# A change to a kernel

A Trainium2 kernel in Tile. Each change is traced through the code before it is run; then its result is given, and at the end why.

## The inputs

From the reference program:

~~~python
D_MODEL = 1024
BATCH = 1
SEQ = 2048
DEPTH = 1
D_MIX = D_MODEL
HEAD_DIM = 64
N_Q_HEADS = 8
N_KV_HEADS = 2
Q_PER_KV = N_Q_HEADS // N_KV_HEADS
D_ATTN = N_Q_HEADS * HEAD_DIM
D_CONV = D_MIX - D_ATTN
CONV_WIDTH = 31
WINDOW = 128
BLOCK = 128
N_BUCKETS = 32
MAX_EXACT = N_BUCKETS // 2
MAX_DISTANCE = 128
D_FF = int(math.ceil(8 * D_MODEL / 3 / 256) * 256)
EPS = 1e-6
D_Q = N_Q_HEADS * HEAD_DIM
D_KV = N_KV_HEADS * HEAD_DIM
D_IN = D_Q + 2 * D_KV + 2 * D_CONV
kernel_name = "hymba_conformer_swa_sink_hybrid"
_drawn_inputs = setup_inputs
def setup_inputs(seed: int = 0) -> dict:
    key = jax.random.key(seed)
    ks = jax.random.split(key, 20)
    f = jnp.float32
    nrm = lambda k, shp, sc: jax.random.normal(k, shp, f) * sc
    gain = lambda k, n: 1.0 + 0.05 * jax.random.normal(k, (n,), f)
    return {
        "x": jax.random.normal(ks[0], (BATCH, SEQ, D_MODEL), f),
        "mix_pre_g": gain(ks[1], D_MODEL),
        "mix_post_g": gain(ks[2], D_MODEL),
        "ffn_pre_g": gain(ks[3], D_MODEL),
        "ffn_post_g": gain(ks[4], D_MODEL),
        "w_in": nrm(ks[5], (D_MODEL, D_IN), D_MODEL ** -0.5),
        "conv_dw": nrm(ks[6], (CONV_WIDTH, D_CONV), CONV_WIDTH ** -0.5),
        "conv_dw_b": nrm(ks[7], (D_CONV,), 0.02),
        "conv_ln_g": gain(ks[8], D_CONV),
        "conv_ln_b": nrm(ks[9], (D_CONV,), 0.02),
        "w_conv_pw": nrm(ks[10], (D_CONV, D_CONV), D_CONV ** -0.5),
        "attn_sinks": nrm(ks[11], (N_Q_HEADS,), 0.5),
        "rel_bias": nrm(ks[12], (N_BUCKETS, N_Q_HEADS), 0.5),
        "w_out": nrm(ks[13], (D_MIX, D_MODEL), D_MIX ** -0.5),
        "w_gate": nrm(ks[14], (D_MODEL, D_FF), D_MODEL ** -0.5),
        "w_up": nrm(ks[15], (D_MODEL, D_FF), D_MODEL ** -0.5),
        "w_down": nrm(ks[16], (D_FF, D_MODEL), D_FF ** -0.5),
    }
def setup_inputs(seed=0):
    import zlib
    import numpy as np
    out = dict(_drawn_inputs(seed))
    spreads = {}
    factors = {'conv_ln_b': 3.676, 'attn_sinks': 8.0}
    for name, (base, spread) in spreads.items():
        noise = np.random.default_rng([zlib.crc32(name.encode()), seed]).standard_normal(out[name].shape)
        drawn = base * np.exp(spread * noise) if base else spread * noise
        out[name] = __import__('jax').numpy.asarray(drawn.astype(out[name].dtype))
    for name, factor in factors.items():
        out[name] = (out[name] * factor).astype(out[name].dtype)
    return out
~~~

## The kernel

This version passes the check below. Parts that the changes do not touch are left out, as marked.

~~~python
import math
from contextlib import ExitStack
import numpy as np
import concourse.bacc as bacc
import concourse.bass as bass
import concourse.tile as tile
from concourse import bass_utils, mybir
from concourse._compat import with_exitstack
from concourse.masks import make_identity
F32 = mybir.dt.float32
F32R = mybir.dt.float32r
BF16 = mybir.dt.bfloat16
I8 = mybir.dt.int8
I32 = mybir.dt.int32
AF = mybir.ActivationFunctionType
ALU = mybir.AluOpType
PSUM = bass.MemoryType.PSUM
DRAM = bass.MemoryType.DRAM
S = 2048
D = 1024
DFF = 2816
P = 128
T = 512
NT = S // T
KC = D // P
NF = DFF // P
TAPS = 31
HALO = TAPS - 1
EPS = 1e-6
NEG = -1e30
@with_exitstack
def layer_kernel(ctx, tc, x, xT, cols, rows, sinks, relb, onehot, w_in, w_pw, w_out, w_gate, w_up, w_down, out):
    nc = tc.nc
    ctx.enter_context(nc.allow_non_contiguous_dma(reason="broadcast and skewed constant loads"))
    cst = ctx.enter_context(tc.tile_pool(name="cst", bufs=1))
    sb = ctx.enter_context(tc.tile_pool(name="sb", bufs=1))
    ps = ctx.enter_context(tc.tile_pool(name="ps", bufs=1, space=PSUM))
    dr = ctx.enter_context(tc.tile_pool(name="dr", bufs=1, space=DRAM))
    uid = [0]
    lab = ["X0"]
    def nm(s):
        uid[0] += 1
        return f"{s}@{lab[0]}_{uid[0]}"
    BUFS = dict(x=4, p=4, wx=1, gb=2, hl=8, ql=4, chl=5, mid=4, mb=2, fa=4, at=2, fc=3, glu=2, yt=1, raw=2, w=6, vd=2)
    def t_(tag, shape, dt=F32):
        return sb.tile(list(shape), dt, tag=tag, name=nm(tag), bufs=BUFS[tag])
    def f4(tag, shape=(P, D)):
        return t_(tag, shape)
    def f2(tag, shape=(P, T)):
        return t_(tag, shape)
    def hl(tag):
        return t_(tag, (P, 2, T), F32R)
    def sm(n, dt=F32):
        kind = "A" if lab[0][0] == "G" else lab[0][0]
        return sb.tile([P, 8], dt, tag="sm" + kind, name=nm("sm"), bufs={"C": 8, "W": 4}.get(kind, 16))[:, 0:n]
    def bank(tag, bufs):
        return ps.tile([P, T], F32, tag=tag, name=nm(tag), bufs=bufs)
    mm = lambda: bank("mm", 4)
    tr = lambda: bank("tr", 3)
    ct = lambda: bank("ct", 1)
    act = nc.scalar.activation
    paced = [False]
    pace = {"main": None, "tied": None}
    def dve(op):
        def emit(*args, **kw):
            r = op(*args, **kw)
            if not paced[0]:
                pace["main"] = r.ins
            elif pace["main"] is not None and pace["main"] is not pace["tied"]:
                tc.add_manual_dep(
                    r.ins,
# ... lines 72 to 77 left out
        return emit
    stt = dve(nc.vector.scalar_tensor_tensor)
    vtt = dve(nc.vector.tensor_tensor)
    vts = dve(nc.vector.tensor_scalar)
    ptt = nc.gpsimd.tensor_tensor
    inlane = [False]
    lead_pe = [None]
    def mat(*args, **kw):
        r = nc.tensor.matmul(*args, **kw)
        if not inlane[0]:
            lead_pe[0] = r
        return r
    def tied(r):
        if lead_pe[0] is not None and lead_pe[0] is not r:
            after_first(lead_pe[0], r)
        return r
    later = []
    def defer(n, emit):
        later.append([n, emit])
    def run_later():
        for item in later:
            item[0] -= 1
        while later and later[0][0] <= 0:
            later.pop(0)[1]()
    def split_w(raw, tag, low=None, made=False, on_pool=True):
        w = tag if not isinstance(tag, str) else hl(tag)
        if made:
            nc.sync.dma_start(w[:, 1].bitcast(F32), low)
        act(w[:, 0], raw, AF.Copy)
        if not made:
            (ptt if on_pool else vtt)(w[:, 1], raw, w[:, 0].bitcast(F32), ALU.subtract)
            if low is not None:
                (nc.gpsimd if on_pool else nc.sync).dma_start(low, w[:, 1].bitcast(F32))
        return w
    def weight(src, low, made, raw=None, on_pool=True):
        if raw is None:
            raw = t_("raw", (P, 2, T))
            nc.sync.dma_start(raw, src)
        return [split_w(raw[:, n], "w", low[n], made, on_pool) for n in range(2)]
    def kweight(u, made, raw=None):
        hs = weight(w_in[u].rearrange("p (a b) -> p a b", a=2), lo_in[u], made, raw, u < TAPS0)
        return [(hs[k // 4][:, 0, (k % 4) * P : (k % 4 + 1) * P], hs[k // 4][:, 1, (k % 4) * P : (k % 4 + 1) * P]) for k in range(KC)]
    def rsqrt(ssq, n, mean_over, beside_taps=True):
        v = sm(n)
        y = sm(n)
        t = sm(n)
        vts(v, ssq, 1.0 / mean_over, EPS, ALU.mult, ALU.add)
        vts(y.bitcast(I32), v.bitcast(I32), 1, None, ALU.logical_shift_right)
        vts(y.bitcast(I32), y.bitcast(I32), -1, 0x5F3759DF, ALU.mult, ALU.add)
        for _ in range(3):
            if beside_taps:
                ptt(t, y, y, ALU.mult)
                ptt(t, t, v, ALU.mult)
                nc.gpsimd.tensor_scalar(t, t, -0.5, 1.5, ALU.mult, ALU.add)
                ptt(y, t, y, ALU.mult)
            else:
                vtt(t, y, y, ALU.mult)
                stt(t, v, -0.5, t, ALU.mult, ALU.mult)
                stt(y, t, 1.5, y, ALU.add, ALU.mult)
        return y
    def rsqrt_one(a, b):
        v, y, w, vs = (sm(1) for _ in range(4))
        stt(v, a, EPS, b, ALU.add, ALU.add)
        vts(y.bitcast(I32), v.bitcast(I32), 1, None, ALU.logical_shift_right)
        vts(y.bitcast(I32), y.bitcast(I32), -1, 0x5F3759DF, ALU.mult, ALU.add)
        vts(vs, v, -(2.0**-13), None, ALU.mult)
        for f, d in ((v, -3.0), (v, -12.0), (vs, 3 * 2.0**-5)):
            stt(w, y, f, y, ALU.mult, ALU.mult)
            stt(y, w, d, y, ALU.add, ALU.mult)
        return y
    def after_first(first, r):
        tc.add_manual_dep(
            r.ins,
            first.ins.name,
            mybir.DependencyInfo(mybir.DependencyClass.NoSync, mybir.DependencyReason.DATA),
            reason="order",
        )
    def three(o, pairs, first=True, last=True):
        n = 3 * len(pairs)
        i = 0
        for (sh, sl), (mh, ml) in pairs:
            for a, b in ((sh, mh), (sh, ml), (sl, mh)):
                mat(o, a, b, start=first and i == 0, stop=last and i == n - 1)
                i += 1
    lo_in = dr.tile([2 * KC - 2, 2, P, T], F32, name="lo_in")
    lo_out = dr.tile([2, KC, P, T], F32, name="lo_out")
    ident = cst.tile([P, P], F32, name="ident")
    make_identity(nc, ident)
    NCOL = cols.shape[1]
    colt = cst.tile([P, NCOL], F32, name="colt")
    nc.sync.dma_start(colt, cols)
    w0 = t_("raw", (P, 2, T))
    x0 = []
    for i in range(4):
        xt = f4("x", (P, 2, T))
        for j in range(2):
            if i == 0:
                nc.sync.dma_start(w0[:, j], w_in[0, :, j * T : (j + 1) * T])
            nc.sync.dma_start(xt[:, j], xT[2 * i + j, :, 0:T])
        x0.append(xt)
    ones = cst.tile([P, 1], F32, name="ones")
    nc.vector.memset(ones, 1.0)
    g_pre = colt[:, 0:8]
    g_ffn = colt[:, 8:16]
    dwb = colt[:, 16:20]
    ln_g = colt[:, 20:24]
    ln_b = colt[:, 24:28]
    dw = colt[:, 28 : 28 + 4 * TAPS].rearrange("p (c j) -> p c j", c=4)
    dwh = dw
    vts(dwh, dw, 0.5, None, ALU.mult)
    lnh = cst.tile([P, 8], F32, name="lnh")
    vts(lnh, colt[:, 20:28], 0.5, None, ALU.mult)
    snk = cst.tile([P, 8], F32, name="snk")
    nc.sync.dma_start(snk, sinks.partition_broadcast(P))
    nsnk = cst.tile([P, 8], F32, name="nsnk")
    vts(nsnk, snk, -1.0, None, ALU.mult)
    mixT = dr.tile([KC, P, S], F32, name="mixT")
    h_scr = dr.tile([S, D], F32, name="h_scr")
    w_join = dr.tile([4, P, D], F32, name="w_join")
    neg = cst.tile([P, 1], F32, name="neg")
    nc.vector.memset(neg, NEG)
    upper = cst.tile([P, P], I8, name="upper")
    nc.vector.memset(upper, 0)
    nc.gpsimd.affine_select(
        out=upper, in_=upper, compare_op=ALU.is_ge, fill=1.0, base=0, pattern=[[-1, P]], channel_multiplier=1
    )
    kz = cst.tile([P, 2, P + T], F32R, name="kz")
    nc.gpsimd.memset(kz[:, :, 0:P].bitcast(F32), 0.0)
    junk = cst.tile([P, D], BF16, name="junk")
    vtok = cst.tile([P, 5, P], F32, name="vtok")
    glu_scr = dr.tile([4, P, S], F32, name="glu_scr")
    hn_scr = dr.tile([S, D], F32, name="hn_scr")
    y_scr = dr.tile([4, P, S], F32, name="y_scr")
    qs = {}
    started = set()
    def load_x(t):
        lab[0] = f"A{t}"
        xs = []
        for i in range(4):
            xt = f4("x", (P, 2, T))
            nc.sync.dma_start(xt, xT[2 * i : 2 * i + 2, :, t * T : (t + 1) * T].rearrange("c p t -> p c t"))
            xs.append(xt)
        started.add(f"x{t}")
        return [xs]
    rn = {}
    def row_norms(ts, tag):
        lab[0] = f"A{ts[0]}"
        n = 4 * len(ts)
        ssq = sm(n)
        for i in range(n):
            xt = f4(tag)
            r0 = ts[0] * T + i * P
            nc.sync.dma_start(xt, x[r0 : r0 + P])
            act(junk, xt, AF.Square, accum_out=ssq[:, i : i + 1])
        r = rsqrt(ssq, n, D)
        for j, t in enumerate(ts):
            rn[t] = r[:, 4 * j : 4 * j + 4]
    def sum_squares(t, xs):
        lab[0] = f"A{t}"
        acc = f2("gb")
        for i in range(4):
            sq = f4("wx", (P, 2, T))
            act(sq, xs[i], AF.Square)
            for j in range(2):
                if i == 0 and j == 0:
                    continue
                vtt(acc, sq[:, 0] if i == 0 else acc, sq[:, j], ALU.add)
        return acc
    def norm_x(t, xs, acc):
        lab[0] = f"A{t}"
        bank_of = mm if t else ct
        if t:
            r = acc
        else:
            o = bank_of()
            for s in range(4):
                mat(o[:, s : s + 1], acc[:, s * P : (s + 1) * P], ones, start=True, stop=True)
            r = rsqrt(o[:, 0:4], 4, D, False)
        dg = f2("gb")
        for s in range(4):
            vts(dg[:, s * P : (s + 1) * P], ident, 0.0, r[:, s : s + 1], ALU.mult, ALU.add)
# ... lines 259 to 261 left out
        for s in range(4):
            nc.tensor.transpose(o[:, s * P : (s + 1) * P], dg[:, s * P : (s + 1) * P], ident)
        rb = f2("gb")
        act(rb, o, AF.Copy)
        yield rb
    def split_x(t, xs, rb, ks):
        lab[0] = f"A{t}"
        hn = []
        for k in ks:
            xk = xs[k // 2][:, k % 2]
            hk = hl(TGA[t][k])
            if rb is None:
                act(hk[:, 0], xk, AF.Copy, scale=g_pre[:, k : k + 1])
                stt(hk[:, 1], xk, g_pre[:, k : k + 1], hk[:, 0].bitcast(F32), ALU.mult, ALU.subtract)
            else:
                stt(xk, xk, g_pre[:, k : k + 1], rb, ALU.mult, ALU.mult)
                act(hk[:, 0], xk, AF.Copy)
                vtt(hk[:, 1], xk, hk[:, 0].bitcast(F32), ALU.subtract)
            hn.append(hk)
        return hn
    def stage_a(t, hn, before_kv, hooks, post=None):
        L = f"A{t}"
# ... lines 284 to 286 left out
        def proj(u):
            w = kweight(u, t > 0, raw0.pop() if raw0 else None)
            o = mm()
            for k in range(KC):
                three(o, [(w[k], (hn[k][:, 0], hn[k][:, 1]))], k == 0, k == KC - 1)
                for _ in range(FILL[k] if t == u == 0 else 0):
                    mat(warm[:, 0:P], ident, ident, start=True, stop=True)
            return o
        def step(u):
            if u in hooks:
                hooks[u]()
            lab[0] = L
        def glu(c, og, oa):
            lab[0] = L
            th = f2("fa")
            if post:
                vtt(th, og, rb, ALU.mult)
                act(th, th, AF.Tanh, scale=0.5)
            else:
                act(th, og, AF.Tanh, scale=0.5)
            if oa is None:
                oa = yield th
            g = f2("fa")
            stt(g, th, 1.0, oa, ALU.add, ALU.mult)
            if post:
                (ptt if 2 * c < TAPS0 else vtt)(g, g, rb, ALU.mult)
            nc.sync.dma_start(glu_scr[c, :, t * T : (t + 1) * T], g)
            started.add(f"g{t}{c}")
            yield
        for c in range(4):
            og = proj(2 * c)
            if post and c == 0:
                yield 5.2
                step(0)
                late = og, proj(1)
                next(post)
                yield 5.2
                step(1)
                continue
            if post and c == 1:
                rb = next(post)
                next(glu(0, *late))
            half = glu(c, og, None)
            next(half)
            yield 5.2
            step(2 * c)
            half.send(proj(2 * c + 1))
            yield 5.2
            step(2 * c + 1)
        before_kv()
        lab[0] = L
        ok = proj(8)
        if t:
            act(kz[:, :, 0:P], kz[:, :, T : T + P].bitcast(F32), AF.Copy)
        if post:
            kt = f2("fa")
            vtt(kt, ok, rb, ALU.mult)
            ok = kt
        act(kz[:, 0, P:], ok, AF.Copy)
        vtt(kz[:, 1, P:], ok, kz[:, 0, P:].bitcast(F32), ALU.subtract)
        yield 5.2
        step(8)
        ov = proj(9)
        vt = f2("fa")
        if post:
            vtt(vt, ov, rb, ALU.mult)
        else:
            act(vt, ov, AF.Copy)
        yield 5.2
        step(9)
        q = []
        for i in range(4):
            oq = proj(10 + i)
            if i == 0:
                pv = mm()
                for s in range(4):
                    nc.tensor.transpose(pv[:, s * P : (s + 1) * P], vt[:, s * P : (s + 1) * P], ident)
                if t:
                    nc.vector.tensor_copy(vtok[:, 0], vtok[:, 4])
                nc.vector.tensor_copy(vtok[:, 1:5].rearrange("p a b -> p (a b)"), pv)
            qi = hl("ql")
            if post:
                qt = f2("fa")
                stt(qt, oq, 0.125, rb, ALU.mult, ALU.mult)
                act(qi[:, 0], qt, AF.Copy)
                vtt(qi[:, 1], qt, qi[:, 0].bitcast(F32), ALU.subtract)
            else:
                act(qi[:, 0], oq, AF.Copy, scale=0.125)
                stt(qi[:, 1], oq, 0.125, qi[:, 0].bitcast(F32), ALU.mult, ALU.subtract)
            q.append(qi)
            yield 5.2
            step(10 + i)
        qs[t] = q
    def stage_b(t):
        L = f"B{t}"
        q = qs[t]
        def front(b):
            lab[0] = L
            first = t == 0 and b == 0
            tok = slice(b * P, (b + 1) * P)
            win = slice(b * P, b * P + 256)
            mx = sm(8)
            pr = f4("p", (P, 8, P))
            for ip in range(2):
                os = [tr().rearrange("p (j k) -> p j k", j=2) for _ in range(2)]
                lead = []
                for j in range(2):
                    i = 2 * ip + j
                    for n, (a, k) in enumerate(((0, 0), (0, 1), (1, 0))):
                        for g in (1, 0):
                            sl = slice(64 * g, 64 * g + 64)
                            r = mat(os[g][:, j], q[i][sl, a, tok], kz[sl, k, win], start=n == 0, stop=n == 2)
                            if lead:
                                after_first(lead[-1], r)
                            if len(lead) < 2:
                                lead.append(r)
                for g in range(2):
                    prev = neg.unsqueeze(2).to_broadcast([P, 2, P]) if first else os[g][:, :, 0:P]
                    nc.vector.copy_predicated(os[g][:, :, P:], upper.unsqueeze(1).to_broadcast([P, 2, P]), prev)
                    for j in range(2):
                        h = 4 * g + 2 * ip + j
                        nc.vector.tensor_tensor_reduce(
                            out=pr[:, h],
                            in0=os[g][:, j, P:],
                            in1=bias[0][:, h],
                            op0=ALU.add,
                            op1=ALU.max,
                            scale=1.0,
                            scalar=NEG,
                            accum_out=mx[:, h : h + 1],
                        )
                yield 1.3
                lab[0] = L
            negm = sm(8)
            stt(negm, mx, -1.0, nsnk, ALU.mult, ALU.min)
            es = sm(8)
            vtt(es, negm, snk, ALU.add)
            act(es, es, AF.Exp)
            den = sm(8)
            for h in range(8):
                act(pr[:, h], pr[:, h], AF.Exp, bias=negm[:, h : h + 1], accum_out=den[:, h : h + 1])
            vtt(den, den, es, ALU.add)
            rd = sm(8)
            nc.vector.reciprocal(rd, den)
            live[b] = pr, rd
            yield YC
        def back(b):
# ... lines 434 to 436 left out
            if not first:
                lab[0] = L
                vd = t_("vd", (P, P))
                vtt(vd, vtok[:, b], vtok[:, b + 1], ALU.subtract)
            for g in range(2):
                lab[0] = L
                hs = slice(4 * g, 4 * g + 4)
                vtt(pr[:, hs], pr[:, hs], rd[:, hs].unsqueeze(2).to_broadcast([P, 4, P]), ALU.mult)
                pg = f4("p", (P, 2, T))
# ... lines 446 to 449 left out
                if not first:
                    nc.gpsimd.affine_select(
                        out=pg[:, 0].rearrange("p (i q) -> p i q", q=P),
                        in_=pg[:, 1].rearrange("p (i q) -> p i q", q=P),
# ... lines 454 to 458 left out
                    )
                pt.append(pg)
                yield 0.9
            yield YP
            lab[0] = L
            o = tr()
            lead = None
            for kb in (1,) if first else (1, 0):
                for g in (1, 0):
                    sl = slice(64 * g, 64 * g + 64)
                    r = mat(o[sl], vtok[:, b + 1, sl] if kb else vd[:, sl], pt[g][:, kb], start=kb == 1, stop=first or kb == 0)
                    if lead is None:
                        lead = r
                    else:
                        after_first(lead, r)
            at = f2("at")
            act(at, o, AF.Copy)
            c0 = t * T + b * P
            nc.scalar.dma_start(
                mixT[0:4, :, c0 : c0 + P].rearrange("c p t -> p c t"), at.rearrange("p (c t) -> p c t", c=4)
            )
            yield 1.8
        live = {}
# ... lines 482 to 488 left out
    def conv_in(t, c):
        g = t_("glu", (P, 576))[:, 0 : HALO + T]
        if t == 0:
            nc.vector.memset(g[:, 0:HALO], 0.0)
            nc.sync.dma_start(g[:, HALO:], glu_scr[c, :, 0:T])
        else:
            nc.sync.dma_start(g, glu_scr[c, :, t * T - HALO : (t + 1) * T])
        y = f2("fc")
        vts(y, g[:, 0:T], dwh[:, c, 0:1], dwb[:, c : c + 1], ALU.mult, ALU.add)
        return g, y
    def turner(yt, ycs):
        def turn(c):
            b = ct()
            for s in range(4):
                nc.tensor.transpose(b[:, s * P : (s + 1) * P], ycs[c][:, s * P : (s + 1) * P], ident)
            act(yt[:, :, c * P : (c + 1) * P], b.rearrange("p (s c) -> p s c", c=P), AF.Copy)
        return turn
    def stage_taps(t):
        L = f"C{t}"
# ... lines 508 to 518 left out
    def stage_tail(t):
        L = f"C{t}"
        lab[0] = L
        yt = t_("yt", (P, 4, 4 * P))
# ... lines 523 to 532 left out
    def conv_tail(t, yt):
        L = f"C{t}"
# ... lines 535 to 590 left out
    def stage_x():
        lab[0] = "X0"
        rel = cst.tile([32, 8], F32, name="rel")
        nc.sync.dma_start(rel, relb)
        oh = f2("fa", (P, 2 * P))
        nc.sync.dma_start(oh[0:32], onehot)
        pb = tr()
        mat(pb[0:8, 0 : 2 * P], rel, oh[0:32], start=True, stop=True)
        bs = f2("fa", (P, 2 * P))
        nc.vector.tensor_copy(bs[0:8], pb[0:8, 0 : 2 * P])
        b_scr = dr.tile([8, 2 * P], F32, name="b_scr")
        nc.sync.dma_start(b_scr, bs[0:8])
        yield 8
        lab[0] = "X0"
        flip = f2("fa", (P, P))
        nc.gpsimd.memset(flip, 0.0)
        nc.gpsimd.affine_select(
            out=flip, in_=flip, compare_op=ALU.not_equal, fill=1.0, base=1 - P, pattern=[[1, P]], channel_multiplier=1
        )
        up = t_("mb", (P, 8, P))
        nc.sync.dma_start(up, bass.AP(tensor=b_scr.tensor, offset=b_scr.offset, ap=[[1, P], [2 * P, 8], [1, P]]))
        yield 8
        lab[0] = "X0"
        t = t_("mb", (P, 8, P))
        for n in range(2):
            o = tr()
            mat(o, flip, up[:, 4 * n : 4 * n + 4].rearrange("p h k -> p (h k)"), start=True, stop=True)
            nc.vector.tensor_copy(t[:, 4 * n : 4 * n + 4].rearrange("p h k -> p (h k)"), o)
        bias.append(t)
        yield 0.1
    def ss(s):
        return slice((s % 4) * P, (s % 4 + 1) * P)
    def block_half(acc, units, n, first, L, bank_of, s0=0):
        cs = slice(n * T, (n + 1) * T)
        for i in range(len(acc)):
            s = i + s0
            lab[0] = L
            o = bank_of()
            three(o, [((a[s // 4][:, 0, ss(s)], a[s // 4][:, 1, ss(s)]), (w[:, 0], w[:, 1])) for a, w in units])
            if first:
                act(acc[i][:, cs], o, AF.Copy)
            else:
                vtt(acc[i][:, cs], acc[i][:, cs], o, ALU.add)
            yield 0.65 * len(units)
    def load_gb(row):
        gb = []
        for n in range(2):
            t = f2("gb")
            nc.sync.dma_start(t, rows[row, n * T : (n + 1) * T].partition_broadcast(P))
            gb.append(t)
        return gb
    def post_scale(acc, gb, r):
        for n in range(2):
            cs = slice(n * T, (n + 1) * T)
            tied(stt(acc[:, cs], acc[:, cs], r, gb[n], ALU.mult, ALU.mult))
    def stage_w(w, spill, G, atag, htag, mtag, bank_of, norm=None, ready=None):
        L = f"W{w}"
        lab[0] = L
        acc = [f4(atag) for _ in range(4)]
        def acts(gi, ms=None):
            aa = []
            for m in ms or load(gi):
                a = hl(htag)
                act(a[:, 0], m, AF.Copy)
                vtt(a[:, 1], m, a[:, 0].bitcast(F32), ALU.subtract)
                aa.append([a])
            return aa
        def load(gi):
            ms = []
            for c in range(G * gi, G * gi + G):
                ms.append(f2(mtag))
                nc.sync.dma_start(ms[-1], mixT[c, :, w * T : (w + 1) * T])
            return ms
        first = load(0)
        if w != 1:
            yield 5.0
            lab[0] = L
        nxt = acts(0, first)
        for gi in range(KC // G):
            aa = nxt
            for n in range(2):
                lab[0] = L
                if n == 0 and w != 1 and gi + 1 < KC // G:
                    rows_next = load(gi + 1)
                if n == 1 and gi + 1 < KC // G and not (ready and G * gi + G == 4):
                    nxt = acts(gi + 1, rows_next if w != 1 else None)
                src = w_out[2 * gi : 2 * gi + 2] if gi < 2 else w_join[2 * gi - 4 : 2 * gi - 2]
                ws = weight(src[:, :, n * T : (n + 1) * T].rearrange("c p t -> p c t"),
                            lo_out[n, 2 * gi : 2 * gi + 2], w > 0)
                yield from block_half(acc, list(zip(aa, ws)), n, gi == 0, L, bank_of)
            if ready and G * gi + G == 4:
                for i, c in enumerate(ready()):
                    if i == Q0 // 2:
                        ld.until("C1")
                        lab[0] = L
                        nxt = acts(gi + 1)
                    yield c
        tail = norm_w(w, spill, acc, mtag)
        if norm:
            norm(tail)
        else:
            yield from tail
    def norm_w(w, spill, acc, mtag):
        L = f"W{w}"
        lab[0] = L
        gb = load_gb(0)
        ssq = sm(4)
        for s in range(4):
            act(junk, acc[s], AF.Square, accum_out=ssq[:, s : s + 1])
            yield 0.5
            lab[0] = L
        r = rsqrt(ssq, 4, D, w < 3)
        yield 3
        lab[0] = L
        ssq2 = sm(4)
        for s in range(4):
            lab[0] = L
            post_scale(acc[s], gb, r[:, s : s + 1])
            r0 = w * T + s * P
            if s == (2 if mtag == "fa" else 0):
                xt = f4("wx")
                nc.sync.dma_start(xt, x[r0 : r0 + P])
                vtt(acc[s], xt, acc[s], ALU.add)
            else:
                for n in range(2):
                    cs = slice(n * T, (n + 1) * T)
                    xt = f2(mtag if s == 1 or w > 1 else "fa")
                    nc.sync.dma_start(xt, x[r0 : r0 + P, cs])
                    vtt(acc[s][:, cs], xt, acc[s][:, cs], ALU.add)
            nc.sync.dma_start(h_scr[r0 : r0 + P], acc[s])
            act(junk, acc[s], AF.Square, accum_out=ssq2[:, s : s + 1])
            yield 5.0
        lab[0] = L
        r2 = rsqrt(ssq2, 4, D, w < 3)
        yield 3
        lab[0] = L
        for s in range(4):
            act(acc[s], acc[s], AF.Copy, scale=r2[:, s : s + 1])
            if spill:
                r0 = w * T + s * P
                nc.scalar.dma_start(hn_scr[r0 : r0 + P], acc[s])
        yield 0.1
        hns[w] = acc
    hns = {}
    def load_cols(w, k, tag):
        t = f2(tag, (P, 4, P))
        nc.sync.dma_start(t, hn_scr[w * T : (w + 1) * T, k * P : (k + 1) * P].rearrange("(s p) c -> p s c", p=P))
        return t
    def split_f(x, w):
        act(w[:, 0], x, AF.Copy)
        return w
    def lo(x, w, on_pool):
        (ptt if on_pool else vtt)(w[:, 1], x, w[:, 0].bitcast(F32), ALU.subtract)
    OPTAG = {
        0: dict(B11=["x"] * 4, B21=["hl"] * 4, T1=["mid", "mid", "mb", "mb"], T2=["ql"] * 4, T3=["p"] * 4,
                T4=["yt", "yt", "mid", "mid"], B22=["hl"] * 4),
        2: dict(B11=["ql"] * 4, B21=["mid"] * 4, T1=["hl"] * 4, T2=["hl"] * 4, T3=["x"] * 4,
                T4=["yt", "yt", "mb", "mb"], B22=["p"] * 4),
    }
    COLTAG = {0: ["fc", "at", "fc", "at"], 2: ["fc", "at", "fc", "at"]}
    def turned(w, k, bank_of, tag):
        c = load_cols(w, k, tag)
        b = bank_of()
        for s in range(4):
            nc.tensor.transpose(b[:, s * P : (s + 1) * P], c[:, s], ident)
        return b
    def op_tile(ws, ops, n, k, spare):
        tag = OPTAG[ws[0]][n][k]
        if tag == "yt":
            if "yt" not in spare:
                spare["yt"] = t_("yt", (P, 2, 2, T), F32R)
            w = spare["yt"][:, k]
        else:
            w = hl(tag)
        ops.setdefault(n, []).append(w)
        return w
    def stage_h_plain(ws, ops, n, off):
        L = f"H{ws[0]}"
        for k in range(4):
            lab[0] = L
            b = turned(ws[0], k + off, tr, COLTAG[ws[0]][k] if ws[0] else "fa")
            u = f2("gb")
            act(u, b, AF.Copy, scale=g_ffn[:, k + off : k + off + 1])
            nc.scalar.dma_start(hT[ws[0] // 2][k + off], u)
            o = op_tile(ws, ops, n, k, {})
            act(o[:, 0], u, AF.Copy)
            lo(u, o, False)
            yield 2.0
    def stage_h_sums(ws, ops):
        L = f"H{ws[0]}"
        spare = {}
        for k in range(4):
            lab[0] = L
            ct_ = COLTAG[ws[0]]
            g1, g2 = g_ffn[:, k : k + 1], g_ffn[:, k + 4 : k + 5]
            own = t_("chl", (P, 2, T))
            nc.sync.dma_start(own, hT[ws[0] // 2][k :: 4].rearrange("j p t -> p j t"))
            own = own[:, 0], own[:, 1]
            b12 = turned(ws[1], k, tr, ct_[2])
            b22 = turned(ws[1], k + 4, tr, ct_[3])
            r = t_("chl", (P, 2, T))
            t = t_("chl", (P, 2, T))
            act(r[:, 1], b12, AF.Copy, scale=g1)
            b = op_tile(ws, ops, "B22", k, spare)
            act(b[:, 0], b22, AF.Copy, scale=g2)
            yield 1.5
            lab[0] = L
            stt(r[:, 0], b12, g1, own[0], ALU.mult, ALU.subtract)
            stt(t[:, 0], b22, g2, r[:, 0], ALU.mult, ALU.subtract)
            stt(r[:, 1], b22, g2, r[:, 1], ALU.mult, ALU.subtract)
            stt(b[:, 1], b22, g2, b[:, 0].bitcast(F32), ALU.mult, ALU.subtract)
            vtt(t[:, 1], own[1], t[:, 0], ALU.subtract)
            yield 3
            for n, x in (("T1", r[:, 0]), ("T2", t[:, 0]), ("T3", r[:, 1]), ("T4", t[:, 1])):
# ... lines 805 to 809 left out
    STEPS = [("A", "A11", "B11"), ("C", "S1", "T1"), ("B", "S2", "T2"), ("A", "A12", "B21"),
             ("B", "S3", "T3"), ("C", "S4", "B22"), ("B", "A22", "T4")]
    MATS = [(src, pr) for pr in range(NF // 2) for src in (w_gate, w_up)]
    def product(o, w, op, first):
        n = 0
        for k in range(4):
            ks = slice(k * P, (k + 1) * P)
            for a, b in ((0, 0), (0, 1), (1, 0)):
                mat(o, w[:, a, ks], op[k][:, b], start=first and n == 0, stop=n == 11, skip_group_check=not first)
                n += 1
    def stage_pre(ws, ops, mid, keep, q0=0, q1=None):
        PRE = PRES[ws[0]]
        q1 = q1 or 2 * PRE
        L = f"F{ws[0]}"
# ... lines 824 to 826 left out
        def load(q):
            if q < q1 and q % 2 == 0:
                lab[0] = L
                half, m = divmod(q, PRE)
                raw = t_("raw", (P, 2, T))
                for j in range(2):
                    src, pr = MATS[m + j]
                    nc.sync.dma_start(raw[:, j], src[2 * pr][:, half * T : (half + 1) * T])
                    raws[q + j] = raw[:, j]
        def fetch(q):
            if PRE <= q < q1:
                lab[0] = L
                kept[q] = f2("gb")
                nc.sync.dma_start(kept[q], keep[q - PRE])
        def split(q):
            if q < q1:
                lab[0] = L
                raw = raws.pop(q)
                wops[q] = split_f(raw, hl("w"))
                lo(raw, wops[q], ws[0] and q % 2 == 1)
        seeded = {}
        def seed(q):
            if PRE <= q < q1:
                lab[0] = L
                seeded[q] = mm()
                act(seeded[q], kept.pop(q), AF.Copy)
# ... lines 853 to 882 left out
    def stage_p1(ws, ops, mid, keep):
        PRE = PRES[ws[0]]
        L = f"F{ws[0]}"
# ... lines 886 to 890 left out
        def loads(m):
            if m < len(MATS):
                lab[0] = L
                src, pr = MATS[m]
                r0 = t_("raw", (P, 2, T))
                nc.sync.dma_start(r0, src[2 * pr].rearrange("p (a b) -> p a b", a=2))
                r1 = t_("chl", (P, 2, T))
                nc.sync.dma_start(r1, src[2 * pr + 1].rearrange("p (a b) -> p a b", a=2))
                raws[m] = dict(A11=r0[:, 0], A12=r0[:, 1], A21=r1[:, 0], A22=r1[:, 1])
        def sums(m):
            if m < len(MATS):
                lab[0] = L
                r = raws[m]
                s12 = t_("chl", (P, 2, T))
                r["S1"], r["S2"] = s12[:, 0], s12[:, 1]
                vtt(r["S1"], r["A21"], r["A22"], ALU.add)
                vtt(r["S2"], r["S1"], r["A11"], ALU.subtract)
                s34 = t_("chl", (P, 2, T))
                r["S3"], r["S4"] = s34[:, 0], s34[:, 1]
                vtt(r["S3"], r["A11"], r["A21"], ALU.subtract)
                vtt(r["S4"], r["A12"], r["S2"], ALU.subtract)
        wops = {}
        kept = {}
        def split(q):
            if q < len(todo):
                m, j, i, n = todo[q]
                lab[0] = L
                wops[q] = split_f(raws[m][STEPS[i][1]], hl("w"))
                lo(raws[m][STEPS[i][1]], wops[q], ws[0] and i in POOL_LO)
        def fetch(m):
            if m < PRE:
                lab[0] = L
                kept[m] = f2("gb")
                nc.sync.dma_start(kept[m], keep[m])
# ... lines 925 to 998 left out
    def stage_tsums(td):
        L = "G0"
        for pr in range(NF // 2):
# ... lines 1002 to 1008 left out
            for to, o, p_, q_ in ((0, b11, b12, b11), (2, b12, b22, b12), (1, b22, b22, b11), (3, b21, b21, b22)):
# ... lines 1010 to 1012 left out
                yield 1
    def finish(L, gb, jobs, pool=True):
        lab[0] = L
        n_ = len(jobs)
        ssq = sm(4)
# ... lines 1018 to 1034 left out
    def stage_p2(ws, am, td, last=False):
        L = f"G{ws[0]}"
# ... lines 1037 to 1041 left out
        def source(ty, pr):
            if ty in (0, 1, 6):
                n = ty == 6
                return w_down[2 * pr + (ty > 0), :, n * T : (n + 1) * T]
            return td[{2: 1, 3: 2, 4: 3, 5: 0}[ty], pr]
        def load(i):
            if i < len(steps):
                lab[0] = L
                ty, pr = steps[i]
                rawa[i] = f2("fc" if last else "at" if i < 2 else "fa")
                nc.sync.dma_start(rawa[i], am[ty, pr])
                if pr % 2 == 0:
                    rb = t_("raw" if last else "mb", (P, 2, T))
                    for j in range(min(2, npr - pr)):
                        nc.sync.dma_start(rb[:, j], source(ty, pr + j))
                        rawb[i + j] = rb[:, j]
        def split(i):
            if i < len(steps):
                lab[0] = L
                b = split_f(rawb[i], hl(("ql" if i >= len(steps) - 4 else "w") if last else "hl"))
                lo(rawb.pop(i), b, False)
                a = split_f(rawa[i], hl("hl"))
                lo(rawa.pop(i), a, False)
                opsd[i] = a, b
        def chain(i, b, start, stop):
            a, w = opsd[i]
            ah, al = a[:, 0, ss(b)], a[:, 1, ss(b)]
            for z, (p_, q_) in enumerate(((ah, w[:, 0]), (ah, w[:, 1]), (al, w[:, 0]))):
                mat(banks[b], p_, q_, start=start and z == 0, stop=stop and z == 2, skip_group_check=True)
        kept = {}
        def home(name, tag, b):
            if (name, b // 2) not in kept:
                kept[name, b // 2] = f4(tag, (P, 2, T))
            return kept[name, b // 2][:, b % 2]
        def copy(b, o, src):
            if b % 2:
                act(o, src, AF.Copy)
            else:
                nc.vector.tensor_copy(o, src)
        sse = sm(4) if last else None
        gbs = []
        def rows_of(b, odd):
            r0 = ws[odd] * T + b * P
            return slice(r0, r0 + P)
        def scale_even(h):
            for b in (2 * h, 2 * h + 1):
                lab[0] = L
                c = home("c11", "x", b)
                act(junk[:, 0:T], c, AF.Square, scale=D**-0.5, accum_out=sse[:, b : b + 1])
                ptt(c, c, gbs[0], ALU.mult)
                yield 4.0
# ... lines 1093 to 1129 left out
        LAST = 6 if last else 0
# ... lines 1131 to 1154 left out
        for b in range(4):
            hts.append(f4("chl"))
            nc.sync.dma_start(hts[b], h_scr[rows_of(b, 0)])
        for b in range(4):
            lab[0] = L
            for i in range(nn, len(steps)):
                chain(i, b, False, i == len(steps) - 1)
            ssq = sm(1)
            act(junk[:, 0:T], banks[b], AF.Square, scale=D**-0.5, accum_out=ssq)
            g = f2("fa")
            vtt(g, banks[b], gbs[1], ALU.mult)
            yield 0.69 * LAST
            lab[0] = L
            r = rsqrt_one(ssq, sse[:, b : b + 1])
            c = home("c11", "x", b)
            for y, n in ((c, 0), (g, 1)):
                cs = slice(n * T, (n + 1) * T)
                stt(y, y, r, hts[b][:, cs], ALU.mult, ALU.add)
                nc.sync.dma_start(out[rows_of(b, 0), cs], y)
    clk = [0.0]
    def since(lane, name, dt):
        return name in lane.done and clk[0] >= lane.done[name] + dt
    class Lane:
        def __init__(self, rate, lag):
            self.lag = lag
            self.rate = rate
            self.rates = {}
            self.items = []
            self.credit = 0.0
            self.done = {}
            self.hold = lambda: False
        def add(self, name, gen, needs=None):
            self.items.append((name, gen, needs))
        def pump(self, dt):
            if self.hold():
# ... lines 1190 to 1210 left out
        def until(self, name):
            while name not in self.done:
                assert self.items, name
                n, gen, needs = self.items[0]
                assert not needs or needs(), n
                inlane[0] = True
                for c in gen:
                    assert c is not None
                inlane[0] = False
                self.done[n] = clk[0]
                self.items.pop(0)
    RC0, RC1, RC2, RC3, RW0, RW, RB, LC = 0.7, 1.1, 0.4, 0.9, 1.7, 1.25, 0.8, 100
    TAPS0 = 6
    NWARM = 9
    FILL = (2, 2, 2, 2, 2, 1, 0, 0)
    CS = 10
    YC = 3
    YP = 1.5
    YL, YL2 = 12, 20
    RT = 0.36
    RP = 0.1
    NS = 12
    AHEAD = 3
    PRES = {0: 20, 2: 16}
    Q0 = 8
    POOL_LO = (3, 6)
    PRE_S0, PRE_S2 = 22, 16
    H1, H2, H3, H4 = 0, 4, 7, 11
    lb = Lane(RB, 0)
    lc = Lane(RC0, LC)
    lw = Lane(RW0, 0)
    lf = Lane(1.2, 0)
    lh = Lane(1.2, 0)
    lt = Lane(RT, 0)
    ld = Lane(2.0, 0)
    lanes = [lb, lc, lw, ld, lf, lh, lt]
    lh.rates = {"N1": 1.2, "S0": 0.9, "H0": 1.2}
    lc.rates = {"T0": RC0, "T1": RC1, "T2": RC2, "T3": RP}
    lw.rates = {"W0": RW0, "C2": RW, "W2": RW, "C3": RW, "W3": RW}
    def run(gen):
        for c in gen:
            clk[0] += c
            for lane in lanes:
                lane.pump(c)
    def mark(gen, name):
        for c in gen:
            yield c
            started.add(name)
    lb.add("X", stage_x(), lambda: "x1" in started)
    lw.add("W0", stage_w(0, True, 2, "x", "hl", "fa", mm), lambda: "A3" in started and "C0" in ld.done)
    TGA = [["hl"] * 8, ["mid"] * 4 + ["chl"] * 4, ["hl"] * 8, ["mid"] * 4 + ["hl"] * 4]
    xa = {}
    warm = mm()
    for _ in range(NWARM):
        mat(warm[:, 0:P], ident, ident, start=True, stop=True)
    hn_a = {0: split_x(0, x0, None, range(KC))}
    for t in range(NT):
        lc.add(f"T{t}", stage_taps(t))
    ld.add("J", stage_join(), lambda: "A1" in started)
    for t in range(2):
        ld.add(f"C{t}", stage_tail(t), lambda t=t: since(lc, f"T{t}", CS))
    for t in range(NT):
        hooks = {}
        if t + 1 < NT:
            def h1(t=t + 1):
                xa[t] = load_x(t)
            def h3(t=t + 1):
                xa[t][2] = next(xa[t][2])
            def h4(t=t + 1):
                hn_a[t] = split_x(t, xa[t][0], xa[t][2], range(4))
            def h5(t=t + 1):
                hn_a[t] += split_x(t, xa[t][0], xa[t][2], range(4, KC))
            def h0(t=t + 1):
                row_norms([t] if t == 1 else [2, 3], "p" if t == 1 else "hl")
            def h2(t=t + 1):
                xa[t] += [rn[t], norm_x(t, xa[t][0], rn[t])]
                next(xa[t][2])
            if t == 0:
# ... lines 1289 to 1299 left out
    mids = [dr.tile([7, NF // 2, P, T], F32, name=f"mids{i}") for i in range(2)]
    hT = [dr.tile([KC, P, T], F32, name=f"hT{i}") for i in range(2)]
    td = dr.tile([4, NF // 2, P, T], F32, name="td")
    keeps = [dr.tile([PRES[2 * i], P, T], F32, name=f"keeps{i}") for i in range(2)]
    ws, ops = (0, 1), {}
    for n, off in (("B11", 0), ("B21", 4)):
        lh.add(n + ".0", stage_h_plain(ws, ops, n, off))
    run(stage_w(1, True, 2, "mid", "hl", "at", mm, norm=lambda g: lh.add("N1", g), ready=lambda: stage_pre(ws, ops, mids[0], keeps[0], 0, Q0)))
    lc.hold = lambda: "S0" not in lh.done
    lh.until("B21.0")
# ... lines 1310 to 1317 left out
    lw.add("C2", stage_tail(2))
    lw.add("W2", stage_w(2, True, 2, "mid", "ql", "at", tr))
    lw.add("C3", stage_tail(3), lambda: since(lc, "T3", CS))
    lw.add("W3", stage_w(3, True, 2, "mid", "ql", "at", tr, norm=lambda g: lw.add("N3", g)))
    lw.add("B11.2", stage_h_plain(ws, ops, "B11", 0))
    run(stage_p2((0, 1), mids[0], td))
# ... lines 1324 to 1330 left out
def _bucket_onehot():
    d = np.arange(P)
    df = np.maximum(d, 1).astype(np.float32)
    large = 16 + (np.log(df / np.float32(16)) / np.float32(math.log(8)) * np.float32(16)).astype(np.int32)
    bucket = np.where(d < 16, d, np.minimum(large, 31))
    oh = np.zeros((32, 2 * P), np.float32)
    i = np.arange(2 * P - 1)
    oh[bucket[(P - 1 - i) % P], i] = 1.0
    return oh
def kernel(x, mix_pre_g, mix_post_g, ffn_pre_g, ffn_post_g, w_in, conv_dw, conv_dw_b,
# ... lines 1341 to 1357 left out
    def kblocks(w):
        n = w.shape[1] // P
        return cc(w.reshape(-1, P, n, P).transpose(2, 1, 0, 3).reshape(n, P, -1))
# ... lines 1361 to 1378 left out
    aps = [nc.dram_tensor(n, a.shape, F32, kind="ExternalInput").ap() for n, a in args]
    out = nc.dram_tensor("out", (S, D), F32, kind="ExternalOutput").ap()
# ... lines 1381 to 1386 left out
~~~

## The check

Each version is built for the chip and then run in the instruction-level simulator with its race detector on. The run must end, and the outputs must be finite and agree with the reference within bounds. A version can fail by a data race, a semaphore race, a deadlock, NaN or inf, wrong values, a read of memory that it has not written, or a refusal by the build. The simulator fills memory that was never written with NaN and refuses most reads of bytes that still belong to an earlier tile. Tile gives a tile its slot at its first write; tiles of one tag take their slots in the order in which the code first writes them, while other ready work may be reordered; a deadlock over slots is found when the kernel is built.

## Change 1, to the kernel above

~~~diff
--- before.py
+++ after.py
@@ -41,7 +41,7 @@
     def nm(s):
         uid[0] += 1
         return f"{s}@{lab[0]}_{uid[0]}"
-    BUFS = dict(x=4, p=4, wx=1, gb=2, hl=8, ql=4, chl=5, mid=4, mb=2, fa=4, at=2, fc=3, glu=2, yt=1, raw=2, w=6, vd=2)
+    BUFS = dict(x=4, p=4, wx=1, gb=2, hl=8, ql=4, chl=4, mid=4, mb=2, fa=4, at=2, fc=3, glu=2, yt=1, raw=2, w=6, vd=2)
     def t_(tag, shape, dt=F32):
         return sb.tile(list(shape), dt, tag=tag, name=nm(tag), bufs=BUFS[tag])
     def f4(tag, shape=(P, D)):
@@ -201,9 +201,9 @@
     nc.gpsimd.affine_select(
         out=upper, in_=upper, compare_op=ALU.is_ge, fill=1.0, base=0, pattern=[[-1, P]], channel_multiplier=1
     )
-    kz = cst.tile([P, 2, P + T], F32R, name="kz")
-    nc.gpsimd.memset(kz[:, :, 0:P].bitcast(F32), 0.0)
-    junk = cst.tile([P, D], BF16, name="junk")
+    kk = cst.tile([P, 2, 2, P + T], F32R, name="kk")
+    nc.gpsimd.memset(kk[:, :, :, 0:P].bitcast(F32), 0.0)
+    junk = cst.tile([P, T], BF16, name="junk")
     vtok = cst.tile([P, 5, P], F32, name="vtok")
     glu_scr = dr.tile([4, P, S], F32, name="glu_scr")
     hn_scr = dr.tile([S, D], F32, name="hn_scr")
@@ -228,7 +228,7 @@
             xt = f4(tag)
             r0 = ts[0] * T + i * P
             nc.sync.dma_start(xt, x[r0 : r0 + P])
-            act(junk, xt, AF.Square, accum_out=ssq[:, i : i + 1])
+            act(xt, xt, AF.Square, accum_out=ssq[:, i : i + 1])
         r = rsqrt(ssq, n, D)
         for j, t in enumerate(ts):
             rn[t] = r[:, 4 * j : 4 * j + 4]
@@ -337,13 +337,17 @@
         lab[0] = L
         ok = proj(8)
         if t:
-            act(kz[:, :, 0:P], kz[:, :, T : T + P].bitcast(F32), AF.Copy)
+            act(kk[:, :, :, 0:P], kk[:, :, :, T : T + P].bitcast(F32), AF.Copy)
         if post:
             kt = f2("fa")
             vtt(kt, ok, rb, ALU.mult)
             ok = kt
-        act(kz[:, 0, P:], ok, AF.Copy)
-        vtt(kz[:, 1, P:], ok, kz[:, 0, P:].bitcast(F32), ALU.subtract)
+        kn = hl(TQ[t])
+        act(kn[:, 0], ok, AF.Copy)
+        vtt(kn[:, 1], ok, kn[:, 0].bitcast(F32), ALU.subtract)
+        for g in range(2):
+            for half in range(2):
+                nc.sync.dma_start(kk[64 * half : 64 * half + 64, g, :, P:].bitcast(F32), kn[64 * g : 64 * g + 64].bitcast(F32))
         yield 5.2
         step(8)
         ov = proj(9)
@@ -364,15 +368,19 @@
                 if t:
                     nc.vector.tensor_copy(vtok[:, 0], vtok[:, 4])
                 nc.vector.tensor_copy(vtok[:, 1:5].rearrange("p a b -> p (a b)"), pv)
-            qi = hl("ql")
+            qn = hl(TQ[t])
             if post:
                 qt = f2("fa")
                 stt(qt, oq, 0.125, rb, ALU.mult, ALU.mult)
-                act(qi[:, 0], qt, AF.Copy)
-                vtt(qi[:, 1], qt, qi[:, 0].bitcast(F32), ALU.subtract)
+                act(qn[:, 0], qt, AF.Copy)
+                vtt(qn[:, 1], qt, qn[:, 0].bitcast(F32), ALU.subtract)
             else:
-                act(qi[:, 0], oq, AF.Copy, scale=0.125)
-                stt(qi[:, 1], oq, 0.125, qi[:, 0].bitcast(F32), ALU.mult, ALU.subtract)
+                act(qn[:, 0], oq, AF.Copy, scale=0.125)
+                stt(qn[:, 1], oq, 0.125, qn[:, 0].bitcast(F32), ALU.mult, ALU.subtract)
+            qi = hl("ql")
+            for g in range(2):
+                for half in range(2):
+                    nc.sync.dma_start(qi[64 * half : 64 * half + 64, g].bitcast(F32), qn[64 * g : 64 * g + 64, half].bitcast(F32))
             q.append(qi)
             yield 5.2
             step(10 + i)
@@ -389,17 +397,10 @@
             pr = f4("p", (P, 8, P))
             for ip in range(2):
                 os = [tr().rearrange("p (j k) -> p j k", j=2) for _ in range(2)]
-                lead = []
-                for j in range(2):
-                    i = 2 * ip + j
-                    for n, (a, k) in enumerate(((0, 0), (0, 1), (1, 0))):
-                        for g in (1, 0):
-                            sl = slice(64 * g, 64 * g + 64)
-                            r = mat(os[g][:, j], q[i][sl, a, tok], kz[sl, k, win], start=n == 0, stop=n == 2)
-                            if lead:
-                                after_first(lead[-1], r)
-                            if len(lead) < 2:
-                                lead.append(r)
+                for g in range(2):
+                    for j in range(2):
+                        for k in range(2):
+                            mat(os[g][:, j], q[2 * ip + j][:, g, tok], kk[:, g, k, win], start=k == 0, stop=k == 1)
                 for g in range(2):
                     prev = neg.unsqueeze(2).to_broadcast([P, 2, P]) if first else os[g][:, :, 0:P]
                     nc.vector.copy_predicated(os[g][:, :, P:], upper.unsqueeze(1).to_broadcast([P, 2, P]), prev)
@@ -690,19 +691,23 @@
             norm(tail)
         else:
             yield from tail
+    def row_squares(x, ssq, s):
+        for n in range(2):
+            act(junk, x[:, n * T : (n + 1) * T], AF.Square, accum_out=ssq[:, 4 * n + s : 4 * n + s + 1])
     def norm_w(w, spill, acc, mtag):
         L = f"W{w}"
         lab[0] = L
         gb = load_gb(0)
-        ssq = sm(4)
+        ssq = sm(8)
         for s in range(4):
-            act(junk, acc[s], AF.Square, accum_out=ssq[:, s : s + 1])
+            row_squares(acc[s], ssq, s)
             yield 0.5
             lab[0] = L
-        r = rsqrt(ssq, 4, D, w < 3)
+        vtt(ssq[:, 0:4], ssq[:, 0:4], ssq[:, 4:8], ALU.add)
+        r = rsqrt(ssq[:, 0:4], 4, D, w < 3)
         yield 3
         lab[0] = L
-        ssq2 = sm(4)
+        ssq2 = sm(8)
         for s in range(4):
             lab[0] = L
             post_scale(acc[s], gb, r[:, s : s + 1])
@@ -718,10 +723,11 @@
                     nc.sync.dma_start(xt, x[r0 : r0 + P, cs])
                     vtt(acc[s][:, cs], xt, acc[s][:, cs], ALU.add)
             nc.sync.dma_start(h_scr[r0 : r0 + P], acc[s])
-            act(junk, acc[s], AF.Square, accum_out=ssq2[:, s : s + 1])
+            row_squares(acc[s], ssq2, s)
             yield 5.0
         lab[0] = L
-        r2 = rsqrt(ssq2, 4, D, w < 3)
+        vtt(ssq2[:, 0:4], ssq2[:, 0:4], ssq2[:, 4:8], ALU.add)
+        r2 = rsqrt(ssq2[:, 0:4], 4, D, w < 3)
         yield 3
         lab[0] = L
         for s in range(4):
@@ -1258,6 +1264,7 @@
             started.add(name)
     lb.add("X", stage_x(), lambda: "x1" in started)
     lw.add("W0", stage_w(0, True, 2, "x", "hl", "fa", mm), lambda: "A3" in started and "C0" in ld.done)
+    TQ = ["wx", "wx", "chl", "chl"]
     TGA = [["hl"] * 8, ["mid"] * 4 + ["chl"] * 4, ["hl"] * 8, ["mid"] * 4 + ["hl"] * 4]
     xa = {}
     warm = mm()
~~~

### Trace

1. The diff, hunk by hunk.
   - `BUFS`: `chl` goes from 5 to 4 slots.
   - `kz` [P,2,640] becomes `kk` [P,2,2,640], and its halo memset covers both size-2 axes. `junk` shrinks from D to T columns.
   - `row_norms`: the square writes back into `xt`.
   - Stage A, keys: the split goes to a staging tile `kn` of tag `TQ[t]`, and four DMAs fill `kk`.
   - Stage A, queries: the split goes to `qn` of tag `TQ[t]`, and four DMAs fill `qi` (tag `ql`).
   - `front`: 24 half-height matmuls with ordering edges become 16 full-height ones over both `ip` trips.
   - `norm_w`: `row_squares` writes half sums into 8 columns, with two adds.
   - `TQ = ["wx","wx","chl","chl"]` is defined.

2. Space per partition. `chl` gives back one (P,2,T) fp32 slot, 4096 bytes. `kz` was 2·640·4 = 5120 bytes and `kk` is 10240, so +5120. `junk` goes from 2048 to 1024, so −1024. The sum is −4096 + 5120 − 1024 = 0. The tags `wx` and `chl` already hold 4 KiB tiles, so `hl(TQ[t])` does not widen them. `sm` always allocates 8 columns. The footprint is unchanged.

3. Do the four key DMAs fill all of `kk`? For g=0, half=0: the destination `kk[0:64, 0, :, 128:640]` is [64,2,512], from `kn[0:64]`, [64,2,512]. For g=0, half=1 the same source goes to partitions 64:128. For g=1 the source is `kn[64:128]`, copied to both halves. All 128 partitions, both g, both splits and columns 128:640 are written. Partitions move by dim 0 only, in separate DMAs, which is what the Trainium skill's SBUF page asks. Both sides are viewed as F32, so no cast is requested on the sync queue.

4. Do the query DMAs build the matching layout? `qi[0:64, g]` gets `qn[64g:64g+64, 0]`, the high part, and `qi[64:128, g]` gets index 1, the low part. The four writes cover [128,2,512]. For one head, contraction over 128 partitions with `kk[:, g, 0]` gives (qh+ql)·kh, and k=1 adds (qh+ql)·kl. The old sum was qh·kh + qh·kl + ql·kh, so the new one adds only the tiny ql·kl. The head index `h = 4 * g + 2 * ip + j` still pairs `q[2*ip+j]` with group g. The values hold.

5. PSUM groups in `front`. Each `os[g]` is one bank, viewed as two 256-column halves. For g=0: j=0 runs k=0 (start) and k=1 (stop), then j=1 starts. By the PSUM page of the Trainium skill, a start clears written bits over the bank and keeps data, and j=0 is already finished. No two groups are open together in a bank. The removed `after_first` edges ordered 64-row tiles; each matmul now spans all 128 rows, so no row tiles run side by side here. TensorE completes matmuls in program order.

6. The halo. For t=0, columns 0:128 of every g and k were zeroed by the memset. For t≥1, `act(kk[:, :, :, 0:P], kk[:, :, :, T:T+P])` copies 512:640 to 0:128, which are disjoint ranges. It precedes the new DMAs in code. The DMAs overwrite bytes of `kk` that the read of the old tail and the matmuls of the previous window use, so Tile orders the overwrite after both. The last window, b=3, reads 384:640, inside the tile. How `before_kv` drains B(t−1) is left out, but its call still precedes the halo copy.

7. Does the name `TQ` exist in time? `stage_a` bodies run in the loop over `NT`, after the assignment; the lanes added just above it are not pumped yet. No printed read of `kz` remains.

8. Can the single `wx` slot lock up? At t=0, `kn` is written by ACT and DVE and read by four DMAs; then `qn` for i=0..3 follows, each read by its own DMAs. A tile's release needs only its own split and copies, whose destinations are `kk` or a `ql` tile. `ql` has 4 slots, and for t=1 each waits for B0's matmuls, which do not need `wx`. W0's `wx` use is gated on `"A3" in started`. Each wait ends.

9. Can four `chl` slots lock up? `TGA[1]` puts four `hn` tiles there, filling all four through `proj(13)` of A1; `TQ[1]` is `wx`, so A1's own staging does not need a fifth. At t=2, five staging tiles pass through `chl` one after another, each freed by its DMAs; `TGA[2]` and `TGA[3]` do not use `chl`.
   `stage_h_sums` takes `own`, `r`, `t`: three per k. The fourth slot takes `own` of k+1, and the next `r` waits for a tile of k, whose printed uses need no later `chl`.
   `stage_p1` takes `r1`, `s12`, `s34` per m. With `r1(m+1)` loaded ahead that makes four, and `s12(m+1)` waits for `s12(m)`, freed after S2's split and S4. The order of calls in `stage_p1`, and any `chl` use in `stage_tsums`, are left out, so a fifth tile needed at once cannot be excluded, but nothing printed requires one.
   In `stage_p2` the four `hts` tiles fill the tag exactly.

10. `junk` at T columns. `row_squares` writes [P,512] twice; `stage_p2` uses `junk[:, 0:T]`; `row_norms` no longer uses it. Its in-place square of `xt` is safe because only the accumulator is read afterwards. Whether `finish` or the tails use wider `junk` is left out.

11. `norm_w`. Columns `4n+s` for n=0,1 and s=0..3 cover 0..7, so all eight are written before `vtt(ssq[:, 0:4], ssq[:, 0:4], ssq[:, 4:8])`. The add yields the full row sums, and `rsqrt` receives four columns. The number of `smW` tiles is unchanged: `ssq`, `v`, `y`, `t`, then again four. The cross-engine and same-engine waits come from Tile.

12. Weighing. Layout, coverage, accumulation and space all close. The riskiest new access is the full-height read of `kk` and `qi`, closed by `kk[64 * half : 64 * half + 64, g, :, P:]` and its query counterpart, which together with the halo's memset and copy write every byte read. The remaining doubt is a slot deadlock on `chl` in left-out code, possible but not shown. The forecast is a pass.

Verdict before the run: it passes the check (chance of passing: 75 in 100).

### Result

The version passed the check. It also gave the right result on a Trainium2 chip.

## Why change 1 passed

A near version deadlocked:

~~~text
DeadlockException: Deadlock detected!
Tile chl@A0_138_948 (needed by I-951, InstActivation from kernel.py::375) is waiting for a slot of tag 'chl' of pool 'sb' (bufs=4); all of that tag's slots are held by chl@A1_130_897, chl@A1_131_901, chl@A1_132_905, chl@A1_133_909.
Tile glu@C0_251_1537 (needed by I-1539, InstDMACopy from kernel.py::494) is waiting for a slot of tag 'glu' of pool 'sb' (bufs=2); all of that tag's slots are held by glu@C0_141_961, glu@C0_88_614.
Tile tr@B0_161_1058 (needed by I-1063, InstMatmult from kernel.py::86) is waiting for a slot of tag 'tr' of pool 'ps' (bufs=3); all of that tag's slots are held by tr@B0_152_1022, tr@B0_153_1023, tr@B0_160_1057.
[cut]
~~~

From that version to this one:

~~~diff
--- before.py
+++ after.py
@@ -1265,5 +1265,5 @@
     lb.add("X", stage_x(), lambda: "x1" in started)
     lw.add("W0", stage_w(0, True, 2, "x", "hl", "fa", mm), lambda: "A3" in started and "C0" in ld.done)
-    TQ = ["chl", "wx", "chl", "chl"]
+    TQ = ["wx", "wx", "chl", "chl"]
     TGA = [["hl"] * 8, ["mid"] * 4 + ["chl"] * 4, ["hl"] * 8, ["mid"] * 4 + ["hl"] * 4]
     xa = {}
~~~

The place most easily broken is the slot supply behind the new staging tiles `kn = hl(TQ[t])` and `qn = hl(TQ[t])`. The change lowers `chl` from 5 slots to 4, while `TGA[1]`, `["mid"] * 4 + ["chl"] * 4`, gives four of tile 1's `hn` tiles to `chl`. Those are first written by `split_x` from a hook during A0, and they stay live until A1's last projection.

With `TQ[0]` equal to `"chl"`, A0's last staging tile is first written after those four. The message shows this: `chl@A0_138_948`, needed by an `InstActivation`, waits while all four slots are held by `chl@A1_130_897`, `chl@A1_131_901`, `chl@A1_132_905` and `chl@A1_133_909`. The holders need A1's projections to finish. Those likely wait behind A0's queries through the attention and convolution work, as the `tr@B0` and `glu@C0` waits suggest; the cut message does not print the whole ring.

`TQ = ["wx", "wx", "chl", "chl"]` keeps A0 and A1 off `chl` while A1's `hn` tiles hold it. Their staging passes through the single `wx` slot, each tile released after its split and its copies. For t=2 and 3, `TGA` uses no `chl`, so staging may go there. The rule, one tag sharing `bufs` slots, comes from the code and the message.

The trace in hindsight. The forecast was right. Steps 8 and 9 decided it: `wx` tiles are freed by their own copies, and `TGA[1]` fills all four `chl` slots. Step 9 closed A1's staging ("A1's own staging does not need a fifth"); the near version's case, A0's staging written after A1's `hn` tiles, went untested, though step 8 puts A0 on `wx`.

Step 4 is false in "adds only the tiny ql·kl" as a reading of the old loop only if a term were lost; recounted, (0,0), (0,1), (1,0) give three products and the new code four, so it stands. 

Steps 6, 9 and 10 left doubts on unprinted lines: `before_kv`, the calls in `stage_p1` and `stage_tsums`, and wider `junk` use. The pass in the simulator and the right result on the chip settle these for this version.

To carry over. When a change adds staging tiles to a tag and cuts its slots, list which long-lived tiles of other stages are first written earlier in that tag and whether their release depends on the new tiles.
